# A change to a kernel

A Trainium2 kernel in raw Bass. Each change is traced through the code before it is run; then its result is given, and at the end why.

## The inputs

From the reference program:

~~~python
D_MODEL = 1024
BATCH = 1
SEQ = 256
DEPTH = 2
RMS_EPS = 1e-6
Q_BLOCK = 128
NEG_INF = -1e30
T5_BUCKETS = 32
T5_MAX_EXACT = T5_BUCKETS // 2
T5_MAX_DISTANCE = 1024
DIFF_HEADS = 4
DIFF_HEAD_DIM = 64
DIFF_QK_WIDTH = DIFF_HEADS * 2 * DIFF_HEAD_DIM
DIFF_V_WIDTH = DIFF_HEADS * 2 * DIFF_HEAD_DIM
MOBA_HEADS = 4
MOBA_HEAD_DIM = 128
MOBA_BLOCK = 256
MOBA_TOPK = 3
MOBA_Q_CHUNK = 32
MOBA_WIDTH = MOBA_HEADS * MOBA_HEAD_DIM
MLA_HEADS = 8
MLA_Q_RANK = 256
MLA_KV_RANK = 128
MLA_NOPE_DIM = 64
MLA_ROPE_DIM = 32
MLA_V_DIM = 64
MLA_WIDTH = MLA_HEADS * MLA_V_DIM
ROPE_THETA = 10000.0
N_BRANCH = 3
BRANCH_WIDTH = 512
N_BIAS_HEADS = DIFF_HEADS + MOBA_HEADS
D_FF = 4 * D_MODEL
IN_SPLITS = (DIFF_QK_WIDTH, DIFF_QK_WIDTH, DIFF_V_WIDTH,
             MOBA_WIDTH, MOBA_WIDTH, MOBA_WIDTH,
             MLA_Q_RANK, MLA_KV_RANK, MLA_ROPE_DIM,
             N_BRANCH * D_MODEL)
IN_OFFSETS = tuple(sum(IN_SPLITS[:i + 1]) for i in range(len(IN_SPLITS) - 1))
def setup_inputs(seed=0):
    out = dict(first_inputs(seed))
    for name, value in second_inputs(seed + 1).items():
        if name != "x":
            out[name + "_2"] = value
    return out
def setup_inputs(seed=0):
    import zlib
    import numpy as np
    out = dict(_drawn_inputs(seed))
    spreads = {}
    factors = {'mla_q_norm': 6.193,
     'mla_kv_norm': 3.008,
     'dn_a_log_2': 5.673,
     'dn_norm_2': 64.0,
     'rk_w2_2': 8.0,
     'rk_a0_2': 4.594,
     'rk_k_k_2': 24.247,
     'rk_k_a_2': 9.051,
     'rk_ln_w_2': 64.0,
     'rk_ln_b_2': 64.0,
     'hy_conv_b_2': 8.0,
     'hy_ffn_b1_2': 7.375,
     'hy_ffn_b2_2': 5.408,
     'hy_ffn_b3_2': 5.146,
     'hy_ffn_freq_2': 8.0,
     'hy_deltas_2': 5.603,
     'ple_norm_2': 4.477,
     'ln_g_2': 4.058,
     'ln_b_2': 3.922}
    for name, (base, spread) in spreads.items():
        noise = np.random.default_rng([zlib.crc32(name.encode()), seed]).standard_normal(out[name].shape)
        drawn = base * np.exp(spread * noise) if base else spread * noise
        out[name] = jnp.asarray(drawn.astype(out[name].dtype))
    for name, factor in factors.items():
        out[name] = (out[name] * factor).astype(out[name].dtype)
    return out
~~~

## The kernel

This version passes the check below. Parts that the changes do not touch are left out, as marked.

~~~python
import math
import numpy as np
import concourse.bass as bass
from concourse import mybir
from concourse.alu_op_type import AluOpType as ALU
FP32 = mybir.dt.float32
FP32R = mybir.dt.float32r
INT32 = mybir.dt.int32
ACT = mybir.ActivationFunctionType
AX = mybir.AxisListType
P = 128
S = 256
# ... lines 13 to 53 left out
def const_tables():
# ... lines 55 to 68 left out
    for d, (incl, strict) in enumerate((((c >= p), (c > p)), ((c <= p), (c < p)))):
        out[f"rk_mask{d}"] = np.concatenate([-1.0 * strict, incl, strict, incl], 1)
        out[f"diagonal{d}"] = strict & block
        for b in LEVELS:
            m = (p // (2 * b) == c // (2 * b)) & (c // b % 2 == 1) & (p // b % 2 == 0)
            out[f"level{d}_{b}"] = m if d == 0 else m.T
# ... lines 75 to 167 left out
class Kernel:
    def __init__(self, nc, dram, table_at, table_words, counts):
# ... lines 170 to 188 left out
        self.bank_use, self.turn, self.ring = [None] * 8, 0, 8
        self.slots_at = self.top
        self.cut = [self.take_parts(f"weights{j}", PIECE) for j in range(SLOTS)]
# ... lines 192 to 205 left out
    def take_parts(self, name, *dims):
        n = int(np.prod(dims))
        parts = []
        for part in ("high", "low"):
            self.top = -(-self.top // 8) * 8 + n
            assert self.top <= self.words
            parts.append(split(self.words_at(self.top - n, n, FP32R, f"{name}_{part}"), *dims))
# ... lines 213 to 220 left out
    def claim(self, *use, bank=None):
        if bank is None:
            bank = self.turn % self.ring
# ... lines 224 to 257 left out
        before = [q for q in range(p % SLOTS, p, SLOTS) if self.pieces[q] is not None]
# ... lines 259 to 321 left out
    def token_major(self, use, pieces, xT, n, ready):
        T = self.T
        banks = [self.claim(*use, t) for t in range(TT)]
        k0, kt = 0, sum(m for _, m in pieces)
# ... lines 326 to 341 left out
    def token_tile(self, use, pieces, t, xT, n, ready, last):
        T = self.T
        for half in range(len(pieces)):
            parts = pieces[half]
            b, k0, kt = self.claim(*use, half, t), 0, sum(m for _, m in parts)
# ... lines 347 to 435 left out
class FirstPlaces:
    def __init__(self, k, x):
# ... lines 438 to 471 left out
        self.scores = [take(SCORE_W) for _ in range(4)]
        self.probsT = [take(SCORE_W) for _ in range(2)]
        k.top = max(k.top, low_end)
        gates = [take(2, S) for _ in range(4)]
# ... lines 476 to 479 left out
        self.u = [take(2, S) for _ in range(2)]
# ... lines 481 to 487 left out
def first_pieces(k):
# ... lines 489 to 496 left out
    for l in range(DEPTH):
# ... lines 498 to 509 left out
        for f in FILL_ORDER + LAST_BRANCH:
            if isinstance(f, int):
                k.columns(("gate", l, f), wi, GATE_IN + f * S)
# ... lines 513 to 685 left out
def gate_tensor(k, f, l, n):
    T = k.T
    b = k.claim("gate", l, n, bank=6 + n % 2)
    p, w = k.weights(("gate", l, n), KT, S)
# ... lines 690 to 695 left out
    ins.then_inc(*T("gate", l, n))
# ... lines 697 to 714 left out
def filling(gate, branch, k, f, l):
    for step in FILL_ORDER:
        yield from gate(k, f, l, step) if isinstance(step, int) else branch(k, f, l, *step)
def attention_tensor(k, f, l):
    nc, T, table = k.nc, k.T, k.table
    k.ring = 6
    fill = filling(gate_tensor, branch_tensor, k, f, l)
# ... lines 722 to 775 left out
    for _ in fill:
        pass
    for g, half in LAST_BRANCH:
        for _ in branch_tensor(k, f, l, g, half):
            pass
    k.ring = 8
# ... lines 782 to 841 left out
def first_normed_vector(k, f, tag, weight_loaded, *ready, pieces=0):
# ... lines 843 to 853 left out
    for _ in range(pieces):
# ... lines 855 to 865 left out
        at, cut = t * D + half * WB, slice(half * WB, (half + 1) * WB)
# ... lines 867 to 884 left out
        at, cut = t * D + half * WB, slice(half * WB, (half + 1) * WB)
        nc.vector.scalar_tensor_tensor(x[:, t, cut], f.flat_junk[:, at:at + WB], stats[:, 6 + t:7 + t], x[:, t, cut],
                                       ALU.mult, ALU.add).then_inc(*V("added_to_x", *tag, t, half))
def projections_vector(k, f, l):
    nc, V, stats = k.nc, k.V, f.stats
    if l == 0:
        first_normed_vector(k, f, ("mix", l), ("pre_loaded", l), ("x_loaded",), pieces=1)
        for _ in range(AHEAD - 1):
# ... lines 893 to 996 left out
def branch_vector(k, f, l, g, half):
# ... lines 998 to 1000 left out
    for m0 in (0, 2):
        tile = 4 * half + m0
        gate, mix = f.gates[4 * g + tile // 2], f.mixT[:, tile:tile + 2, :]
        V.wait_ge(("branch", l, g, half, m0), ("gate_made", l, 4 * g + tile // 2))
        nc.vector.tensor_tensor(gate if g else mix, split(k.bank("branch", l, g, half, m0), 2, S), gate, ALU.mult
                                ).then_inc(*V("free", "branch", l, g, half, m0))
        yield
def attention_vector(k, f, l):
    nc, V, stats = k.nc, k.V, f.stats
    fill = filling(gate_vector, branch_vector, k, f, l)
# ... lines 1011 to 1028 left out
    def steps(count):
        for _ in range(count):
# ... lines 1031 to 1098 left out
    for _ in fill:
        pass
    last_branch_vector(k, f, l)
def last_branch_vector(k, f, l):
    nc, V = k.nc, k.V
    for g, half in LAST_BRANCH:
# ... lines 1105 to 1107 left out
        for m0, tile in enumerate(tiles):
            gate = f.gates[4 * g + tile // 2]
            V.wait_ge(("branch", l, g, half, 2 * m0), ("gate_made", l, 4 * g + tile // 2))
            nc.vector.tensor_tensor(gate, split(k.bank("branch", l, g, half, 2 * m0), 2, S), gate, ALU.mult
# ... lines 1112 to 1176 left out
def first_normed_scalar(k, f, tag, *ready, pieces=0):
# ... lines 1178 to 1182 left out
    for _ in range(pieces):
# ... lines 1184 to 1188 left out
        cut, n = slice(half * WB, (half + 1) * WB), 48 + 2 * t + half
# ... lines 1190 to 1206 left out
def projections_scalar(k, f, l):
    nc, A, stats = k.nc, k.A, f.stats
    if l == 0:
        first_normed_scalar(k, f, ("mix", l), ("x_loaded",), pieces=1)
        for _ in range(AHEAD - 1):
# ... lines 1212 to 1265 left out
def gate_scalar(k, f, l, n):
# ... lines 1267 to 1270 left out
    A.wait_ge(("gate", l, n))
# ... lines 1272 to 1277 left out
    nc.scalar.activation(f.gates[n], split(k.bank("gate", l, n), 2, S), ACT.Tanh, scale=0.5).then_inc(*A("free", "gate", l, n))
# ... lines 1279 to 1289 left out
def attention_scalar(k, f, l):
    nc, A = k.nc, k.A
    fill = filling(gate_scalar, branch_scalar, k, f, l)
# ... lines 1293 to 1301 left out
    def steps(count):
        for _ in range(count):
# ... lines 1304 to 1341 left out
    for _ in fill:
        pass
    for g, half in LAST_BRANCH:
        for _ in branch_scalar(k, f, l, g, half):
            pass
# ... lines 1347 to 1380 left out
def gate_gpsimd(k, f, l, n):
    nc, G = k.nc, k.G
    G.wait_ge(("free", "gate", l, n))
    nc.gpsimd.tensor_scalar(f.gates[n], f.gates[n], 0.5, 0.5, ALU.mult, ALU.add).then_inc(*G("gate_made", l, n))
def branch_gpsimd(k, f, l, g, half):
# ... lines 1386 to 1388 left out
    for m0 in (0, 2):
        tile = 4 * half + m0
        gate, mix = f.gates[4 * g + tile // 2], f.mixT[:, tile:tile + 2, :]
        G.wait_ge(("free", "branch", l, g, half, m0), G)
        nc.gpsimd.tensor_tensor(mix, mix, gate, ALU.add).then_inc(*G("added", l, g, tile))
class ClosePlaces:
    def __init__(self, k, i, x, mixed, hT, free_at):
# ... lines 1396 to 1399 left out
        self.gate = take(TT, D)
# ... lines 1401 to 1464 left out
    cut = slice(half * WB, (half + 1) * WB)
# ... lines 1466 to 1473 left out
def centred_vector(k, i, c, t):
    nc, V = k.nc, k.V
    V.wait_ge(V, ("close_rows", i))
    nc.vector.scalar_tensor_tensor(c.gate[:, t, :], c.x[:, t, :], c.stats[:, 14 + t:15 + t], c.rows[:, 0, :], ALU.add, ALU.mult
                                   ).then_inc(*V())
def layer_normed_vector(k, i, c, t):
# ... lines 1480 to 1482 left out
    for half in range(2):
        cut = slice(half * WB, (half + 1) * WB)
        nc.vector.scalar_tensor_tensor(c.x[:, t, cut], c.gate[:, t, cut], stats[:, 18 + t:19 + t], c.rows[:, 1, cut], ALU.mult, ALU.add
                                       ).then_inc(*V("layer_normed", i, t, half))
def close_vector(k, i, c, meanwhile=None):
# ... lines 1488 to 1531 left out
    for half in range(2):
        cut = slice(half * WB, (half + 1) * WB)
        for t in CLOSE_ORDER[i]:
            V.wait_ge(("free", "ple_gate", i, half, t), V)
            nc.vector.tensor_tensor(c.gate[:, t, cut], c.gate[:, t, cut], c.e[:, t, cut], ALU.mult).then_inc(*V())
            V.wait_ge(V)
            nc.vector.tensor_tensor(x[:, t, cut], x[:, t, cut], c.gate[:, t, cut], ALU.add).then_inc(*V("closed_half", i, half, t))
# ... lines 1539 to 1543 left out
def close_scalar(k, i, c, meanwhile=None):
# ... lines 1545 to 1566 left out
        cut = slice(half * WB, (half + 1) * WB)
# ... lines 1568 to 1575 left out
    for half in range(2):
        cut = slice(half * WB, (half + 1) * WB)
        for t in CLOSE_ORDER[i]:
            A.wait_ge(("ple_gate", i, half, t))
            nc.scalar.activation(c.gate[:, t, cut], k.bank("ple_gate", i, half, t), ACT.Sigmoid).then_inc(*A("free", "ple_gate", i, half, t))
# ... lines 1581 to 1590 left out
class EvenPlaces:
    def __init__(self, k, x):
# ... lines 1593 to 1599 left out
        self.raw = [take(2, S + 4) for _ in range(2)]
# ... lines 1601 to 1607 left out
        X, NX, XT, masked = (take(8, P) for _ in range(4))
# ... lines 1609 to 1623 left out
        self.silu_dn = take(TT, WB)
# ... lines 1625 to 1631 left out
        self.silu_rk = split(k.words_at(raw_at, TT * WB), TT, WB)
# ... lines 1633 to 1640 left out
        self.kkT, self.bT, self.tmp = (take(4, S) for _ in range(3))
# ... lines 1642 to 1655 left out
def even_pieces(k):
# ... lines 1657 to 1661 left out
    k.by_rows(("silu", "dn"), w_in, DN_GATE_IN)
    for n in range(7):
        k.columns(("shifted", n), w_in, RK_IN + n * S)
    k.by_rows(("silu", "rk"), w_in, RK_GATE_IN)
    close_pieces(k, 0)
    for half in range(2):
        k.hold(("w_out_2", 0, 0, half), ("o", "rk", 0, TT - 1), ("decayed", 1))
def even_sync(k, e):
# ... lines 1670 to 1682 left out
    k.load_beyond(("silu", "rk", 1))
# ... lines 1684 to 1687 left out
class Filler:
    def __init__(self, *steps):
        self.steps = chain(*steps)
    def __call__(self, n=1):
        for _ in range(n):
            next(self.steps, None)
    def finish(self):
        for _ in self.steps:
            pass
def silu_tensor(k, e, which):
    T = k.T
    banks = [k.claim("silu", which, t, bank=6 + t) for t in range(TT)]
    for half in range(2):
        p, w = k.weights(("silu", which, half), KT // 2, WB)
        for t in range(TT):
            for kk in range(KT // 2):
                ins = k.product(banks[t], [part[:, half * KT // 2 + kk, t * P:(t + 1) * P] for part in e.hT],
                                [part[:, kk, :] for part in w], half + kk == 0, half == 1 and kk == KT // 2 - 1)
            ins.then_inc(*(T("silu", which, t) if half else T()))
            if t == TT - 1:
                T.same("used", p)
            yield
def shifted_tensor(k, e):
    T = k.T
    for n in range(7):
        b = k.claim("shifted", n, bank=6 + n % 2)
        p, w = k.weights(("shifted", n), KT, S)
        for j in range(2 * KT):
            m, kk = j // KT, j % KT
            ins = k.product(b[:, m * S:(m + 1) * S], [part[:, kk, m * P:(m + 1) * P] for part in w],
                            [part[:, kk, :] for part in e.hT], kk == 0, kk == KT - 1)
            if j in (5, 10):
                yield
        ins.then_inc(*T("shifted", n))
        T.same("used", p)
        yield
# ... lines 1724 to 1738 left out
    nc, T = k.nc, k.T
    n = sel.shape[1]
    sums = e.stats[:, 88:88 + TT * 4 * n]
    yield
    b = k.claim("l2", *tag)
    T.wait_ge(("squares", *tag))
    for t in range(TT):
        for j in range(4):
            at = (t * 4 + j) * n
            ins = nc.tensor.matmul(b[:, at:at + n], squares[:, j, t * P:(t + 1) * P], sel, start=True, stop=True)
    ins.then_inc(*T("l2", *tag))
    yield
    yield
    rows = P // n
    for t in range(TT):
        b = k.claim("l2_rows", *tag, t)
        T.wait_ge(("l2_scale", *tag))
        for j in range(4):
            for q in range(n):
                at = (t * 4 + j) * n + q
                ins = nc.tensor.matmul(b[q * rows:(q + 1) * rows, j * P:(j + 1) * P], sums[:, at:at + 1].to_broadcast([P, rows]),
                                       k.table("ident"), start=True, stop=True)
        ins.then_inc(*T("l2_rows", *tag, t))
def tokens_tensor(k, tag, src, fill, *ready):
    for t in range(TT):
        four_transposes(k, ("tokens", *tag, t), lambda j: src[:, j, t * P:(t + 1) * P], *ready)
    fill()
def row_groups(d):
    return [range(4 * g, 4 * g + 4) for g in (range(4) if d == 0 else range(3, -1, -1))]
def rows_tensor(k, e, v, tag, d):
    nc, T = k.nc, k.T
    select = split(k.table("select"), BLOCK, P)
    for g, rows in enumerate(row_groups(d)):
        b = k.claim("rows", *tag, g)
        T.wait_ge(("compact", *tag))
        for j, row in enumerate(rows):
            ins = nc.tensor.matmul(b[:, j * P:(j + 1) * P], select[:, row, :], v.compact.rearrange("p a b -> p (a b)"), start=True, stop=True)
        ins.then_inc(*T("rows", *tag, g))
def level_tensor(k, e, v, tag, i):
    X, XT, NX, masked = v.X, v.XT, v.NX, v.masked
    for g in range(2):
        four_tensor(k, ("nx", *tag, i, g), lambda j: masked[:, 4 * g + j, :], lambda j: X[:, 4 * g + j, :],
                    ("masked", *tag, i), ("x", *tag, i, g))
    for g in range(2):
        if i == 0:
            four_tensor(k, ("xnx", *tag, i, g), lambda j: XT[:, 4 * g + j, :], lambda j: NX[:, 4 * g + j, :],
                        ("free", "nx", *tag, i, g), ("xt", *tag, i, g))
        four_tensor(k, ("xnxT", *tag, i, g), lambda j: NX[:, 4 * g + j, :], lambda j: XT[:, 4 * g + j, :],
                    ("free", "nx", *tag, i, g), ("xt", *tag, i, g))
def halves_in_order(d):
    lo, hi = slice(0, 64), slice(64, P)
    return (lo, hi) if d == 0 else (hi, lo)
def solve_tensor(k, v, tag, inv, which, rhs, U, work, width, fill, *ready):
    nc, T = k.nc, k.T
    first, then = halves_in_order(tag[1])
    whole = slice(0, P)
    steps = ((v.XT, rhs, whole, whole, ready), (v.masked, U, first, then, [("solved", *tag, 0)]),
             (v.XT, work, then, then, [("solved", *tag, 1)]))
    for j, (mats, right, rows, out, wait) in enumerate(steps):
        b = k.claim("solve", *tag, j)
        T.wait_ge(("xt", *inv, 2, 0), ("xt", *inv, 2, 1), ("masked", *inv, 2), *wait)
        for i, u in enumerate(which):
            ins = nc.tensor.matmul(b[out, i * width:(i + 1) * width], mats[rows, u, out], right[rows, i, :], start=True, stop=True)
        ins.then_inc(*T("solve", *tag, j))
        fill()
def even_tensor(k, e):
    nc, T, table = k.nc, k.T, k.table
    k.turn_tensor(("even_xT",), e.x, KT, lambda t, g: [("added_to_x", "mlp", DEPTH - 1, t, g // 4)])
    h_ready = k.turned("even_xT")
    for part in range(3):
# ... lines 1809 to 1815 stand in the diff
        fill()
    for _ in l2_tensor(k, e, ("k",), squares, table("ones")[:, 0:1]):
        fill()
    tokens_tensor(k, ("k",), e.qkvT[:, 1], fill, ("l2_done", "k"))
# ... lines 1820 to 1835 stand in the diff
        b = k.claim(name, d)
        T.wait_ge(("g_ready",))
        nc.tensor.matmul(b[:, 0:8], left, g, start=True, stop=True).then_inc(*T(name, d))
    fill()
    for c in range(TT):
        four_tensor(k, ("decay", d, c), lambda h: g[:, c, h:h + 1].to_broadcast([P, P]), lambda h: incl)
    fill()
    fill(2)
    for c in range(TT):
        cut = slice(c * P, (c + 1) * P)
        for right, name in ((0, "AT"), (1, "NT")):
# ... lines 1847 to 1858 stand in the diff
    state = lambda h: e.state[:, h * P:(h + 1) * P]
    for step in range(TT):
        c = step if d == 0 else TT - 1 - step
        cut, tag = slice(c * P, (c + 1) * P), ("dn", d, step)
        if step:
            four_tensor(k, ("kS", *tag), lambda h: e.qkvT[:, 1, h, cut], state, ("state", "dn", d))
        fill()
        solve_tensor(k, e.inverse_dn, tag, inv, range(4 * c, 4 * c + 4), rhs4, U4, work4, P, fill, ("rhs", *tag))
        four_tensor(k, ("o", *tag), lambda h: e.AT[:, 4 * c + h, :], lambda h: U4[:, h, :], ("solved", *tag, 2))
        if step == 0:
            fill()
            four_tensor(k, ("kU", *tag), lambda h: e.k_tok[:, c, h * P:(h + 1) * P], lambda h: work4[:, h, :], ("tailed", *tag))
            fill()
        else:
            four_tensor(k, ("qS", *tag), lambda h: e.qkvT[:, 0, h, cut], state)
def w_lora_tensor(k, e, d):
    nc, T = k.nc, k.T
    rows, row = slice(64 * d, 64 * d + 64), slice(64 + 32 * d, 65 + 32 * d)
    for t in range(TT):
        b = k.claim("w_lora", d, t)
        T.wait_ge(("lora_tanh",))
        nc.tensor.matmul(b, e.loraT[rows, 0, t * P:(t + 1) * P], e.lora[rows, 0, :], start=True, stop=False)
        nc.tensor.matmul(b, k.table("ones")[row, :], e.lora[row, 1, :], start=False, stop=True).then_inc(*T("w_lora", d, t))
def w_sums_tensor(k, e, d, pairs):
    nc, T, middle = k.nc, k.T, k.table("middle")
    for m in pairs:
        b = k.claim("w_sums", d, m)
        T.wait_ge(("w_made", d))
        left = [e.cur[:, t, m * P:(m + 1) * P] for t in range(TT)]
        for t in range(TT):
            nc.tensor.matmul(b[:, t * W_SUMS:(t + 1) * W_SUMS], left[t], middle[:, 0:W_SUMS], start=True, stop=True)
        nc.tensor.matmul(b[:, 2 * W_SUMS:2 * W_SUMS + 1], left[0], middle[:, P:P + 1], start=True, stop=False)
        nc.tensor.matmul(b[:, 2 * W_SUMS:2 * W_SUMS + 1], left[1], middle[:, P + 1:P + 2], start=False, stop=True
                         ).then_inc(*T("w_sums", d, m))
def prepared_tensor(k, e):
    nc, T, table = k.nc, k.T, k.table
    for m0 in (0, 2):
        b = k.claim("a_lora", m0)
        T.wait_ge(("shifted_done", 6))
        for j in range(2):
            ins = nc.tensor.matmul(b[:, j * S:(j + 1) * S], e.lora[0:LORA, 1, (m0 + j) * P:(m0 + j + 1) * P], e.loraT[0:LORA, 1, :],
                                   start=True, stop=True)
        ins.then_inc(*T("a_lora", m0))
    yield
    yield
    yield
    yield from l2_tensor(k, e, ("kk",), e.tmp, table("head_sel"))
    w_lora_tensor(k, e, 0)
    yield
    tokens_tensor(k, ("rk_v",), e.rkvT[:, 2], lambda n=1: None)
    yield
    b = k.claim("bonus")
    T.wait_ge(("bonus_terms",))
    for t in range(TT):
        for m in range(4):
            ins = nc.tensor.matmul(b[:, 8 * t + 2 * m:8 * t + 2 * m + 2], e.tmp[:, m, t * P:(t + 1) * P], table("head_sel"),
                                   start=True, stop=True)
    ins.then_inc(*T("bonus"))
    w_sums_tensor(k, e, 0, (0, 1))
    yield
    w_sums_tensor(k, e, 0, (2, 3))
    w_lora_tensor(k, e, 1)
    yield
    yield
    yield
    for h in range(0, RK_HEADS, 2):
        matrices_tensor(k, e, 0, range(h, h + 2))
        yield
def rwkv_tensor(k, e):
    for n in range(len(RK_UNITS) + 1):
        if 0 < n < len(RK_UNITS):
            matrices_tensor(k, e, n, range(0, 4))
        if n:
            level_tensor(k, e, e.inverse_rk[(n - 1) % 2], ("rk", *RK_UNITS[n - 1]), 0)
        if 0 < n < len(RK_UNITS):
            matrices_tensor(k, e, n, range(4, RK_HEADS))
        if n:
            level_tensor(k, e, e.inverse_rk[(n - 1) % 2], ("rk", *RK_UNITS[n - 1]), 1)
            pair_sums_tensor(k, e, n - 1, "a_sums")
        if n < len(RK_UNITS):
            rows_tensor(k, e, e.inverse_rk[n % 2], ("rk", *RK_UNITS[n]), RK_UNITS[n][0])
# ... lines 1940 to 1945 left out
def matrices_tensor(k, e, n, heads):
# ... lines 1947 to 1949 left out
    cut, tag = slice(c * P, (c + 1) * P), ("rk", d, step)
# ... lines 1951 to 1958 left out
def pair_sums_tensor(k, e, n, name):
# ... lines 1960 to 1962 left out
    cut, tag = slice(c * P, (c + 1) * P), ("rk", d, step)
# ... lines 1964 to 1966 left out
    T.wait_ge(("M_masked", *tag), ("tokens_done", "rk_v", 0), ("tokens_done", "rk_v", 1), *([("state", "rk", d)] if step else []),
# ... lines 1968 to 1983 left out
def solved_tensor(k, e, n):
# ... lines 1985 to 1987 left out
    cut, tag = slice(c * P, (c + 1) * P), ("rk", d, step)
    heads = lambda a: split(a, 8, 64)
    turn = lambda: k.turn_tensor(("mixedT", 0), e.mixed, KT, [None, [("mixed_done", 1)]], 1)
    fill = second_calls(turn if n == len(RK_UNITS) - 1 else lambda: None)
# ... lines 1992 to 2006 left out
def silu_vector(k, ahead=True):
    for half in range(2):
        if ahead:
            k.low_of_next()
        yield
        yield
def shifted_vector(k, e):
    nc, V = k.nc, k.V
    for n in range(7):
        k.low_of_next()
        yield
        yield
        part, m0, r = n // 2, 2 * (n % 2), e.raw[n % 2]
        for j in range(2):
            rows = P if part < 3 or j == 0 else LORA
            f = 4 * part + m0 + j
            y = (e.rkvT[:, part, m0 + j, :] if part < 3 else e.loraT[:, j, :])[0:rows, :]
            rr = r[0:rows, j, :]
            V.wait_ge(("free", "shifted", n))
            for side, at in ((0, 1), (1, 3)):
                if side:
                    V.wait_ge(V)
                nc.vector.scalar_tensor_tensor(y, rr[:, at:at + S], e.mu[0:rows, side, f:f + 1], y, ALU.mult, ALU.add).then_inc(*V())
        V.same("shifted_done", n)
        yield
# ... lines 2032 to 2048 left out
        cut = slice(t * P, (t + 1) * P)
# ... lines 2050 to 2070 left out
def substitute_vector(k, v, tag, d, between=()):
    nc, V = k.nc, k.V
    X, XT, inner, terms = v.X, v.XT, v.inner, v.terms
    done = 0
    for g, rows in enumerate(row_groups(d)):
        V.wait_ge(("free", "rows", *tag, g))
        for j in rows if d == 0 else reversed(rows):
            if j == (0, BLOCK - 1)[d]:
                continue
            upto = slice(0, j + 1) if d == 0 else slice(j, BLOCK)
            V.wait_ge(V)
            nc.vector.tensor_tensor(terms[:, :, upto], inner[:, :, upto], v.rows[:, upto, :, j].rearrange("p k u -> p u k"), ALU.mult
                                    ).then_inc(*V())
            V.wait_ge(V)
            nc.vector.tensor_reduce(inner[:, :, j:j + 1], terms[:, :, upto], AX.X, ALU.add, negate=True).then_inc(*V())
            done += 1
            for column, step in between:
                if column == done:
                    step()
    V.wait_ge(V)
    nc.vector.tensor_tensor(XT.rearrange("p u (b c) -> p u b c", c=BLOCK), inner.unsqueeze(2).to_broadcast([P, 8, P // BLOCK, BLOCK]),
                            split(k.table("same"), P // BLOCK, BLOCK).unsqueeze(1).to_broadcast([P, 8, P // BLOCK, BLOCK]), ALU.mult
                            ).then_inc(*V("xt", *tag, 0, 0))
    V.same("xt", *tag, 0, 1)
    V.wait_ge(V)
    nc.vector.transpose(X.rearrange("p a b -> p (a b)"), XT.rearrange("p a b -> p (a b)")).then_inc(*V("x", *tag, 0, 0))
    V.same("x", *tag, 0, 1)
def level_mask_vector(k, v, tag, NT, d, i):
    nc, V = k.nc, k.V
    V.wait_ge(*([("nx", *tag, i - 1, 1)] if i else []))
    nc.vector.tensor_tensor(v.masked, NT, k.table(f"level{d}_{LEVELS[i]}").unsqueeze(1).to_broadcast([P, 8, P]), ALU.mult
                            ).then_inc(*V("masked", *tag, i))
def level_vector(k, v, tag, i):
    nc, V = k.nc, k.V
    for g in range(2):
        for name, use, dst in (("x", "xnx", v.X), ("xt", "xnxT", v.XT))[i:]:
            part = dst[:, 4 * g:4 * g + 4]
            V.wait_ge((use, *tag, i, g))
            nc.vector.tensor_tensor(part, part, split(k.bank(use, *tag, i, g), 4, P), ALU.subtract).then_inc(*V("free", use, *tag, i, g))
            V.same(name, *tag, i + 1, g)
def solve_vector(k, tag, U, n, width, fill):
    nc, V = k.nc, k.V
    fill()
    fill()
    V.wait_ge(("solve", *tag, 2))
    rows = halves_in_order(tag[1])[1]
    nc.vector.tensor_tensor(U[rows], U[rows], split(k.bank("solve", *tag, 2)[:, 0:n * width], n, width)[rows], ALU.subtract
                            ).then_inc(*V("solved", *tag, 2))
    V.same("free", "solve", *tag, 2)
    fill()
def even_vector(k, e):
    nc, V, table = k.nc, k.V, k.table
    stats = e.stats
    for r in e.raw:
        V.wait_ge(V)
        nc.vector.memset(r.rearrange("p a b -> p (a b)"), 0.0).then_inc(*V())
    V.same("raw_zeroed", 0)
    k.turn_vector(("even_xT",), e.hT, KT)
    for part in range(3):
        for m0 in (0, 2):
            k.low_of_next()
            r = e.raw[m0 // 2]
            V.wait_ge(("free", "conv", part, m0), ("even_loaded",))
            for tap in (0, 1, 3, 4):
                V.wait_ge(V)
                for j in range(2):
                    f, y = 4 * part + m0 + j, e.qkvT[:, part, m0 + j, :]
                    nc.vector.scalar_tensor_tensor(y, r[:, j, tap:tap + S], e.cw[:, tap, f:f + 1], y, ALU.mult, ALU.add).then_inc(*V())
            V.same("conv_done", part, m0)
# ... lines 2140 to 2146 stand in the diff
        fill()
    ea, z, ex = e.gate_columns()[:3]
    nc.vector.scalar_tensor_tensor(ex, z, -1.0, z, ALU.mult, ALU.min).then_inc(*V("minus_abs"))
    for _ in l2_vector(k, e, ("k",), e.qkvT[:, 1], None, table("ones")[:, 0:1], 1.0):
        fill()
    delta_gates_vector(k, e)
    tokens_vector(k, ("k",), e.k_tok, fill)
    tokens_vector(k, ("v",), e.v_tok, fill)
    delta_vector(k, e, 0, fill)
    fill.finish()
    fill = Filler(prepared_vector(k, e))
    delta_vector(k, e, 1, fill)
    fill.finish()
    rwkv_vector(k, e)
    V.same("mixer_done", 0, "V")
def gate_delta_vector(k, e, t):
    nc, V = k.nc, k.V
    V.wait_ge(("free", "silu", "dn", t))
    gate = split(e.silu_dn[:, t, :], 4, P)
    nc.vector.tensor_tensor(gate, gate, e.dn_norm.unsqueeze(1).to_broadcast([P, 4, P]), ALU.mult).then_inc(*V())
def normed_delta_vector(k, e, t):
    nc, V = k.nc, k.V
    sums, scale = e.stats[:, 4 * t:4 * t + 4], e.stats[:, 8 + 4 * t:12 + 4 * t]
    o = e.o_dn[:, t, :]
    V.wait_ge(("delta_squares", t))
    nc.vector.tensor_scalar(scale, sums, 1.0 / P, EPS_RMS, ALU.mult, ALU.add).then_inc(*V("variance", "o_dn", t))
    yield
    V.wait_ge(("deviation", "o_dn", t))
    nc.vector.reciprocal(scale, scale).then_inc(*V("delta_scale", t))
    yield
    V.wait_ge(("delta_scaled", t))
    nc.vector.tensor_tensor(o, o, e.silu_dn[:, t, :], ALU.mult).then_inc(*V())
def delta_sums_vector(k, e):
    nc, V = k.nc, k.V
    ea, z = e.gate_columns()[:2]
    for t in range(TT):
        V.wait_ge(("beta_made", t))
        nc.vector.tensor_tensor(z[:, t, :], k.bank("ab", t)[:, 0:8], e.dt_bias, ALU.add).then_inc(*V("free", "ab", t))
    V.wait_ge(V)
def delta_gates_vector(k, e):
    nc, V = k.nc, k.V
    ea, z, ex, big, ser = e.gate_columns()
    V.wait_ge(("a_exp",))
    nc.vector.tensor_scalar(ea, ea, -1.0, None, ALU.mult).then_inc(*V())
    V.wait_ge(("log_made",))
    nc.vector.tensor_scalar(ser, ex, -0.25, 1.0 / 3.0, ALU.mult, ALU.add).then_inc(*V())
    for constant in (-0.5, 1.0):
        V.wait_ge(V)
        nc.vector.tensor_tensor(ser, ser, ex, ALU.mult).then_inc(*V())
        V.wait_ge(V)
        nc.vector.tensor_scalar(ser, ser, constant, None, ALU.add).then_inc(*V())
    V.wait_ge(V)
    nc.vector.tensor_tensor(ser, ser, ex, ALU.mult).then_inc(*V())
    V.wait_ge(V)
    nc.vector.tensor_scalar(ex, ex, 0.02, None, ALU.is_lt).then_inc(*V())
    nc.vector.tensor_tensor(ser, ser, big, ALU.subtract).then_inc(*V())
    V.wait_ge(V)
    nc.vector.tensor_tensor(ser, ser, ex, ALU.mult).then_inc(*V())
    V.wait_ge(V)
    nc.vector.tensor_tensor(big, big, ser, ALU.add).then_inc(*V())
    V.wait_ge(V)
    nc.vector.scalar_tensor_tensor(big, z, 0.0, big, ALU.max, ALU.add).then_inc(*V())
    V.wait_ge(V)
    nc.vector.tensor_tensor(e.g_beta[:, 0], big, ea.unsqueeze(1).to_broadcast([P, TT, 8]), ALU.mult).then_inc(*V("g_ready"))
def delta_vector(k, e, d, fill):
    nc, V, table = k.nc, k.V, k.table
    incl, strict = k.inclusive(d), k.strict(d)
    beta, decay, NT = e.beta(d), e.decay, e.NT
    Gc, tail, eG = (e.dn_column(j) for j in (5, 6, 7))
# ... lines 2216 to 2242 left out
    inv, v = ("dn", d), e.inverse_dn
# ... lines 2244 to 2252 left out
    for step in range(TT):
        c = step if d == 0 else TT - 1 - step
        tag = ("dn", d, step)
# ... lines 2256 to 2270 left out
        if d and step:
            next(normed, None)
            fill.finish()
            compact_vector(k, e.inverse_rk[0], ("rk", *RK_UNITS[0]), e.M[0][:, :, 0, :], 0, V)
# ... lines 2275 to 2295 left out
def prepared_vector(k, e):
    nc, V, table = k.nc, k.V, k.table
    kkT, bT, tmp = e.kkT, e.bT, e.tmp
    V.wait_ge(("shifted_done", 6), *[("used", k.piece[("shifted", n)]) for n in (5, 6)])
# ... lines 2300 to 2329 left out
def rwkv_vector(k, e):
# ... lines 2331 to 2336 left out
    for n in range(len(RK_UNITS) + 1):
        tag, v = ("rk", *RK_UNITS[n - 1]), e.inverse_rk[(n - 1) % 2]
# ... lines 2339 to 2345 left out
        if 0 < n < len(RK_UNITS):
            masked_vector(k, e, n, range(4, RK_HEADS))
            compact_vector(k, e.inverse_rk[n % 2], ("rk", *RK_UNITS[n]), e.M[n % 2][:, :, 0, :], RK_UNITS[n][0], V)
# ... lines 2349 to 2357 left out
        if n < len(RK_UNITS):
            substitute_vector(k, e.inverse_rk[n % 2], ("rk", *RK_UNITS[n]), RK_UNITS[n][0],
                              [(11, solved)] if n else [(1, more_of_delta), (8, more_of_delta)])
            level_mask_vector(k, e.inverse_rk[n % 2], ("rk", *RK_UNITS[n]), e.M[n % 2][:, :, 0, :], RK_UNITS[n][0], 0)
            if n == 0:
                more_of_delta()
                for _ in decay:
                    pass
        else:
            for _ in normed[1]:
                pass
# ... lines 2369 to 2374 left out
    for t in (1, 0):
        for _ in normed[t]:
            pass
def normed_heads_vector(k, e, t):
# ... lines 2379 to 2390 left out
    V.wait_ge(V, ("new_state", "rk", 1, 0))
# ... lines 2392 to 2409 left out
    V.wait_ge(V, ("free", "silu", "rk", t))
    nc.vector.tensor_tensor(o, o, e.silu_rk[:, t, :], ALU.mult).then_inc(*V("mixed_done", t))
# ... lines 2412 to 2424 left out
def masked_vector(k, e, n, heads):
    nc, V = k.nc, k.V
    tag, d = ("rk", *RK_UNITS[n]), RK_UNITS[n][0]
    if n < 2:
        V.wait_ge(V)
    else:
        V.wait_ge(("o", "rk", *RK_UNITS[n - 2]))
# ... lines 2432 to 2436 left out
def summed_vector(k, e, n):
    nc, V = k.nc, k.V
    d, step = RK_UNITS[n]
    tag = ("rk", d, step)
# ... lines 2441 to 2447 left out
    if step == 0:
# ... lines 2449 to 2454 left out
        V.same("state", "rk", d)
def silu_scalar(k, e, which, dst, *ready):
    nc, A = k.nc, k.A
    for half in range(2):
        if which == "dn":
            k.high_of_next()
        yield
        yield
    for t in range(TT):
        A.wait_ge(("silu", which, t), *ready)
        nc.scalar.activation(dst[:, t, :], k.bank("silu", which, t), ACT.Silu).then_inc(*A("free", "silu", which, t))
def shifted_scalar(k, e):
    nc, A = k.nc, k.A
    for n in range(7):
        k.high_of_next()
        yield
        yield
        A.wait_ge(("shifted", n), ("shifted_done", n - 2) if n >= 2 else ("conv_done", 2, 2 * n))
        part, m0, b = n // 2, 2 * (n % 2), split(k.bank("shifted", n), 2, S)
        nc.scalar.activation(e.raw[n % 2][:, :, 2:2 + S], b, ACT.Copy).then_inc(*A())
        if n == 0:
            A.wait_ge(("mu_made",))
        for j in range(2):
            rows, f = P if part < 3 or j == 0 else LORA, 4 * part + m0 + j
            y = (e.rkvT[:, part, m0 + j, :] if part < 3 else e.loraT[:, j, :])[0:rows, :]
            nc.scalar.activation(y, b[0:rows, j, :], ACT.Copy, scale=e.mu_c[0:rows, f:f + 1]
                                 ).then_inc(*A(*(("free", "shifted", n) if j else ())))
        yield
def l2_scalar(k, e, tag, n):
    nc, A = k.nc, k.A
    sums = e.stats[:, 88:88 + TT * 4 * n]
    yield
    yield
    A.wait_ge(("l2_variance", *tag))
    nc.scalar.activation(sums, sums, ACT.Sqrt).then_inc(*A("l2_deviation", *tag))
    yield
def tokens_scalar(k, tag, dst, fill):
    nc, A = k.nc, k.A
    A.wait_ge(("tokens", *tag, 1))
    nc.scalar.activation(dst[:, 1, :], k.bank("tokens", *tag, 1), ACT.Copy).then_inc(*A("free", "tokens", *tag, 1))
    A.same("tokens_done", *tag, 1)
    fill()
def rows_scalar(k, v, tag, d):
    nc, A = k.nc, k.A
    for g, rows in enumerate(row_groups(d)):
        A.wait_ge(("rows", *tag, g))
        nc.scalar.activation(v.rows[:, rows[0]:rows[0] + 4].rearrange("p k u c -> p (k u c)"), k.bank("rows", *tag, g), ACT.Copy
                             ).then_inc(*A("free", "rows", *tag, g))
def level_scalar(k, v, tag, i):
    nc, A = k.nc, k.A
    for g in range(2):
        A.wait_ge(("nx", *tag, i, g))
        nc.scalar.activation(v.NX[:, 4 * g:4 * g + 4], split(k.bank("nx", *tag, i, g), 4, P), ACT.Copy).then_inc(*A("free", "nx", *tag, i, g))
def normed_delta_scalar(k, e, t):
    nc, A = k.nc, k.A
    A.wait_ge(("delta_out", 1, t))
    for h in range(4):
        cut = slice(h * P, (h + 1) * P)
        nc.scalar.activation(e.squares[:, cut], e.o_dn[:, t, cut], ACT.Square, accum_out=e.stats[:, 4 * t + h:4 * t + h + 1]).then_inc(*A())
    A.same("delta_squares", t)
    yield
    k.rstd_scalar(("o_dn", t), e.stats[:, 8 + 4 * t:12 + 4 * t])
    yield
    A.wait_ge(("delta_scale", t))
    for h in range(4):
        cut = slice(h * P, (h + 1) * P)
        nc.scalar.activation(e.o_dn[:, t, cut], e.o_dn[:, t, cut], ACT.Copy, scale=e.stats[:, 8 + 4 * t + h:9 + 4 * t + h]).then_inc(*A())
    A.same("delta_scaled", t)
def solve_scalar(k, tag, U, work, n, width, fill):
    nc, A = k.nc, k.A
    for j, dst, rows in ((0, U, slice(0, P)), (1, work, halves_in_order(tag[1])[1])):
        A.wait_ge(("solve", *tag, j))
        nc.scalar.activation(dst[rows], split(k.bank("solve", *tag, j)[:, 0:n * width], n, width)[rows], ACT.Copy
                             ).then_inc(*A("solved", *tag, j))
        A.same("free", "solve", *tag, j)
        fill()
    fill()
def even_scalar(k, e):
    nc, A, table = k.nc, k.A, k.table
    A.wait_ge(("layer_done", DEPTH - 1))
    k.turn_scalar(("even_xT",), e.hT, KT)
    squares = split(e.squares, 4, S)
    for part in range(3):
        for m0 in (0, 2):
            k.high_of_next()
            A.wait_ge(("conv", part, m0), ("conv_done", part - 1, m0) if part else ("raw_zeroed", 0))
            b = split(k.bank("conv", part, m0), 2, S)
            nc.scalar.activation(e.raw[m0 // 2][:, :, 2:2 + S], b, ACT.Copy).then_inc(*A())
            if part + m0 == 0:
                A.wait_ge(("even_loaded",))
            for j in range(2):
                f = 4 * part + m0 + j
                nc.scalar.activation(e.qkvT[:, part, m0 + j, :], b[:, j, :], ACT.Copy, scale=e.cw[:, 2, f:f + 1]
                                     ).then_inc(*A(*(("free", "conv", part, m0) if j else ())))
            if (part, m0) == (2, 0):
                A.wait_ge(A)
# ... lines 2551 to 2558 stand in the diff
        A.wait_ge(("ab", t))
        nc.scalar.activation(e.g_beta[:, 1, t, :], k.bank("ab", t)[:, 8:16], ACT.Sigmoid).then_inc(*A("beta_made", t))
    for _ in l2_scalar(k, e, ("q",), 1):
        fill()
    A.wait_ge(("l2", "q"))
    nc.scalar.activation(squares, e.qkvT[:, 1], ACT.Square).then_inc(*A("squares", "k"))
    ea, z, ex, big, ser = e.gate_columns()
    nc.scalar.activation(ea, e.a_log, ACT.Exp).then_inc(*A("a_exp"))
    A.wait_ge(("minus_abs",))
    nc.scalar.activation(ex, ex, ACT.Exp).then_inc(*A())
    A.wait_ge(A)
    nc.scalar.activation(big, ex, ACT.Ln, bias=1.0).then_inc(*A("log_made"))
    for _ in l2_scalar(k, e, ("k",), 1):
        fill()
    tokens_scalar(k, ("k",), e.k_tok, fill)
    tokens_scalar(k, ("v",), e.v_tok, fill)
    delta_scalar(k, e, 0, fill)
    fill.finish()
    second = decay_scalar(k, e, 1)
    fill = Filler(prepared_scalar(k, e, second))
    delta_scalar(k, e, 1, fill)
    fill.finish()
    rwkv_scalar(k, e, second)
    A.same("mixer_done", 0, "A")
def delta_scalar(k, e, d, fill):
    nc, A = k.nc, k.A
    Gc, tail, eG = (e.dn_column(j) for j in (5, 6, 7))
    U4, work4 = (split(a, 4, P) for a in (e.U, e.work))
    A.wait_ge(("free", "Gsum", d))
    nc.scalar.activation(tail, tail, ACT.Exp).then_inc(*A())
    nc.scalar.activation(eG, Gc, ACT.Exp).then_inc(*A("eG", d))
    fill()
    fill()
    A.wait_ge(("free", "decay", d, 1))
    nc.scalar.activation(e.decay, e.decay, ACT.Exp).then_inc(*A("decay_exp", d))
    fill(2)
    fill(2 if d else 3)
    rows_scalar(k, e.inverse_dn, ("dn", d), d)
# ... lines 2597 to 2602 stand in the diff
            next(normed, None)
        fill()
        solve_scalar(k, tag, U4, work4, 4, P, fill)
        if step == 0:
            fill()
            A.wait_ge(("kU", *tag))
            nc.scalar.activation(e.state, k.bank("kU", *tag), ACT.Copy).then_inc(*A("free", "kU", *tag))
            A.same("state", "dn", d)
            if d:
                normed = normed_delta_scalar(k, e, c)
                next(normed)
            fill()
            if d:
                next(normed)
def prepared_scalar(k, e, second):
    nc, A = k.nc, k.A
    A.wait_ge(("shifted_done", 6), *[("used", k.piece[("shifted", n)]) for n in (5, 6)])
    nc.scalar.activation(e.loraT[:, 0, :], e.loraT[:, 0, :], ACT.Tanh).then_inc(*A("lora_tanh"))
    for m0 in (0, 2):
        A.wait_ge(("a_lora", m0))
        for j in range(2):
            nc.scalar.activation(e.bT[:, m0 + j, :], k.bank("a_lora", m0)[:, j * S:(j + 1) * S], ACT.Sigmoid,
                                 bias=e.a0[:, m0 + j:m0 + j + 1]).then_inc(*A("a_made", m0 + j))
        A.same("free", "a_lora", m0)
    yield
    yield
    yield
    yield from l2_scalar(k, e, ("kk",), 2)
    yield
    tokens_scalar(k, ("rk_v",), e.v_rk, lambda n=1: None)
    yield from decay_scalar(k, e, 0)
    next(second)
def rwkv_scalar(k, e, decay):
    nc, A = k.nc, k.A
    no_fill = lambda n=1: None
    for n in range(len(RK_UNITS) + 1):
        tag, v = ("rk", *RK_UNITS[n - 1]), e.inverse_rk[(n - 1) % 2]
        for i in range(len(LEVELS) - 1):
            if n:
                level_scalar(k, v, tag, i)
            if n == len(RK_UNITS) and i == 0:
                k.rstd_scalar(("o_rk", 1), e.stats[:, 80:88])
        delta = normed_delta_scalar(k, e, 0) if n == 0 else iter(())
        next(delta, None)
        if n < len(RK_UNITS):
            rows_scalar(k, e.inverse_rk[n % 2], ("rk", *RK_UNITS[n]), RK_UNITS[n][0])
        for _ in delta:
            pass
        for _ in decay if n == 0 else ():
            pass
        if n:
            turn = second_calls(lambda: k.turn_scalar(("mixedT", 0), e.close.hT, KT, 1)) if n == len(RK_UNITS) else no_fill
            solve_scalar(k, tag, split(e.U, 8, 64), split(e.work, 8, 64), 8, 64, turn)
            if tag[2] == 0:
                for name, dst in (("db", e.db_tok), ("dk", e.dk_tok)):
                    A.wait_ge((name, *tag))
                    nc.scalar.activation(dst, k.bank(name, *tag), ACT.Copy).then_inc(*A("free", name, *tag))
        if n == len(RK_UNITS) - 1:
            k.high_up_to(("w_out_2", 0, 0, 1))
        elif n == len(RK_UNITS):
            k.high_up_to(("w_out_2", 0, 1, 1))
    k.rstd_scalar(("o_rk", 0), e.stats[:, 80:88])
def decay_scalar(k, e, d):
    nc, A = k.nc, k.A
    for t in range(TT):
        A.wait_ge(("w_lora", d, t), *([("w_sums", 0, 3)] if d else []))
        nc.scalar.activation(e.cur[:, t, :], k.bank("w_lora", d, t), ACT.Sigmoid).then_inc(*A("free", "w_lora", d, t))
    A.same("w_made", d)
    yield
    sums = lambda m, part: split(k.bank("w_sums", d, m)[:, 0:2 * W_SUMS], TT, W_SUMS)[:, :, part]
    before, upto = slice(0, P), slice(1, W_SUMS)
# ... lines 2674 to 2676 left out
    for m0 in (0, 2):
        pair = range(m0, m0 + 2)
        for m in pair:
            A.wait_ge(("w_sums", d, m), ("qS", "dn", 1, 1) if d else ("bonus",))
# ... lines 2681 to 2691 left out
def level_gpsimd(k, v, tag, NT, d, i):
    nc, G = k.nc, k.G
    G.wait_ge(("nx", *tag, i - 1, 1) if i else ("NT_made", *tag))
    nc.gpsimd.tensor_tensor(v.masked, NT, k.table(f"level{d}_{LEVELS[i]}").unsqueeze(1).to_broadcast([P, 8, P]), ALU.mult
                            ).then_inc(*G("masked", *tag, i))
def even_gpsimd(k, e):
    for d in range(2):
        for i in range(len(LEVELS)):
            level_gpsimd(k, e.inverse_dn, ("dn", d), e.NT, d, i)
    k.G.same("mixer_done", 0, "G")
class OddPlaces:
    def __init__(self, k, x, even_close):
# ... lines 2704 to 2713 left out
        self.H = [take(2, 5, WB) for _ in range(HY_ORDER)]
# ... lines 2715 to 3026 left out
    nc, V, mag, cut = k.nc, k.V, o.mag[n][hf], HALVES[hf]
# ... lines 3028 to 3043 left out
    nc, V, cut = k.nc, k.V, HALVES[hf]
# ... lines 3045 to 3066 left out
    nc, V, cut = k.nc, k.V, HALVES[hf]
# ... lines 3068 to 3218 left out
        cut = slice(half * WB, (half + 1) * WB)
# ... lines 3220 to 3281 left out
~~~

## The check

Each version is built for the chip and then run in the instruction-level simulator with its race detector on. The run must end, and the outputs must be finite and agree with the reference within bounds. A version can fail by a data race, a semaphore race, a deadlock, NaN or inf, wrong values, a read of memory that it has not written, or a refusal by the build. The simulator fills memory that was never written with NaN and refuses most reads of bytes that still belong to an earlier tile.

## Change 1, to the kernel above

~~~diff
--- before.py
+++ after.py
@@ -1809,7 +1809,7 @@
         for m0 in (0, 2):
             k.pair(("conv", part, m0), ("conv", part, m0), e.hT, h_ready)
     k.ring = 6
-    fill = Filler(silu_tensor(k, e, "dn"), shifted_tensor(k, e), silu_tensor(k, e, "rk"))
+    fill = Filler(silu_tensor(k, e, "dn"), shifted_tensor(k, e))
     k.token_major(("ab",), [(("ab",), KT)], e.hT, DN_AB, h_ready)
     squares = split(e.squares, 4, S)
     for _ in l2_tensor(k, e, ("q",), squares, table("ones")[:, 0:1]):
@@ -1820,16 +1820,15 @@
     tokens_tensor(k, ("v",), e.qkvT[:, 2], fill, ("conv_silu", 2, 2))
     delta_tensor(k, e, 0, fill)
     fill.finish()
-    k.ring = 8
-    fill = Filler(prepared_tensor(k, e))
-    delta_tensor(k, e, 1, fill)
+    fill, gate = Filler(prepared_tensor(k, e)), Filler(silu_tensor(k, e, "rk"))
+    delta_tensor(k, e, 1, fill, gate)
     fill.finish()
     rwkv_tensor(k, e)
     for t in CLOSE_ORDER[0]:
         if t == 0:
             k.turn_tensor(("mixedT", 0), e.mixed, KT, [[("mixed_done", t)] for t in range(TT)], t)
         w_out_tensor(k, 0, e.close, t)
-def delta_tensor(k, e, d, fill):
+def delta_tensor(k, e, d, fill, gate=None):
     nc, T, table = k.nc, k.T, k.table
     incl, g, beta = k.inclusive(d), e.g(d), e.beta(d)
     for name, left in (("Gc", incl), ("Gsum", table("ones"))):
@@ -1847,12 +1846,18 @@
             four_tensor(k, (name, d, c), lambda h: e.qkvT[:, 1, h, cut], lambda h: e.qkvT[:, right, h, cut], ("l2_done", "k"))
         four_tensor(k, ("beta", d, c), lambda h: beta[:, c, h:h + 1].to_broadcast([P, P]), lambda h: table("ident"))
         if d:
+            gate()
             fill()
     inv = ("dn", d)
     if d == 0:
         fill(3)
+    else:
+        gate()
     rows_tensor(k, e, e.inverse_dn, inv, d)
     fill(4 if d else 5)
+    if d:
+        gate.finish()
+        k.ring = 8
     for i in range(len(LEVELS) - 1):
         level_tensor(k, e, e.inverse_dn, inv, i)
     rhs4, U4, work4 = (split(a, 4, P) for a in (e.rhs, e.U, e.work))
@@ -2140,7 +2145,7 @@
     nc.vector.tensor_tensor(e.mu_c, e.mu[:, 0, :], e.mu[:, 1, :], ALU.add).then_inc(*V())
     V.wait_ge(V)
     nc.vector.tensor_scalar(e.mu_c, e.mu_c, -1.0, 1.0, ALU.mult, ALU.add).then_inc(*V("mu_made"))
-    fill = Filler(silu_vector(k), shifted_vector(k, e), silu_vector(k, False))
+    fill = Filler(silu_vector(k), shifted_vector(k, e))
     k.low_of_next()
     delta_sums_vector(k, e)
     for _ in l2_vector(k, e, ("q",), e.qkvT[:, 0], None, table("ones")[:, 0:1], P ** -0.5):
@@ -2551,8 +2556,7 @@
                 nc.scalar.activation(squares, e.qkvT[:, 0], ACT.Square).then_inc(*A("squares", "q"))
             A.wait_ge(("conv_done", part, m0))
             nc.scalar.activation(e.qkvT[:, part, m0:m0 + 2, :], e.qkvT[:, part, m0:m0 + 2, :], ACT.Silu).then_inc(*A("conv_silu", part, m0))
-    fill = Filler(silu_scalar(k, e, "dn", e.silu_dn), shifted_scalar(k, e),
-                  silu_scalar(k, e, "rk", e.silu_rk, ("shifted_done", 5), ("shifted_done", 6)))
+    fill = Filler(silu_scalar(k, e, "dn", e.silu_dn), shifted_scalar(k, e))
     k.high_of_next()
     A.wait_ge(("even_loaded",))
     for t in range(TT):
@@ -2597,6 +2601,9 @@
     fill(4 if d else 5)
     for i in range(len(LEVELS) - 1):
         level_scalar(k, e.inverse_dn, ("dn", d), i)
+    if d:
+        for _ in silu_scalar(k, e, "rk", e.silu_rk, ("shifted_done", 5), ("shifted_done", 6)):
+            pass
     for step in range(TT):
         c, tag = step if d == 0 else TT - 1 - step, ("dn", d, step)
         if d and step:
~~~

### Trace

1. The diff, in order.
   - `even_tensor`, first hunk: `silu_tensor(k, e, "rk")` leaves the direction-0 filler. It uses banks 6 and 7, `e.hT` and two weight pieces.
   - Second hunk: `k.ring = 8` before direction 1 goes. `gate = Filler(silu_tensor(k, e, "rk"))` is passed to `delta_tensor(k, e, 1, fill, gate)`.
   - `delta_tensor`: for `d == 1`, `gate()` runs in each trip over `c` and once before `rows_tensor`. After `fill(4)`, `gate.finish()` and `k.ring = 8` run, ahead of the levels.
   - `even_vector`: `silu_vector(k, False)` is dropped.
   - `even_scalar`: `silu_scalar(... "rk" ...)` is dropped from the filler.
   - `delta_scalar`: for `d == 1`, the whole rk `silu_scalar` runs after the `level_scalar` loop and before the step loop.

2. Vector hunk. With `ahead=False`, `silu_vector` reaches only its bare `yield`s, so it issues no instruction and no `low_of_next`. Removing it removes no wait and no increment. The rk branch of `silu_scalar` likewise skips `k.high_of_next()` because of `if which == "dn"`. Piece preparation therefore keeps its count: two calls for dn and seven for shifted, on each engine. This closes.

3. The gate generator. `silu_tensor` yields once per half, so there are two yields.
   - Trip `c = 0`: `gate()` claims banks 6 and 7 (`bank=6 + t`), then issues half 0 with start true on the first product.
   - Trip `c = 1`: it issues half 1 and increments `T("silu", "rk", 0)` and `T("silu", "rk", 1)`.
   - The third `gate()` and `gate.finish()` find nothing left; `next(self.steps, None)` makes that harmless.

   `gate=None` in direction 0 is never called, since every call stands under `if d` or the `else` of `if d == 0`.

4. Could the ring hand out bank 6 or 7 while the two halves accumulate? `bank = self.turn % self.ring` with ring 6 gives 0 to 5 only. The ring stays 6 from before the direction-0 filler to `gate.finish()`. The group open in banks 6 and 7 across other products is therefore untouched. The last explicit users are shifted 6 (bank 6) and shifted 5 (bank 7), freed by `A(... ("free", "shifted", n) ...)` in the direction-0 filler. This closes for the group itself.

5. Memory of the gate. `e.silu_rk` lies over `raw_at`, the place of `raw`: 2 × 2 × 260 = 1040 words against 2 × 512 = 1024. The moved `silu_scalar` still waits on `("shifted_done", 5), ("shifted_done", 6)`, so the raw rows are read out first. The reader in `normed_heads_vector` waits on `("free", "silu", "rk", t)`. Whether a direction-1 buffer lies over `e.hT`, which is now read later, stands in left-out lines; nothing is concluded from it.

6. Who frees banks 6 and 7 after the ring widens? The rk product's bank is released only by `A("free", "silu", which, t)`, on the activation in `silu_scalar`. In the new scalar program that activation comes after
   `for i in range(len(LEVELS) - 1): level_scalar(k, e.inverse_dn, ("dn", d), i)`.
   Tensor, meanwhile, sets `k.ring = 8` just before its own `level_tensor` loop. Does a level product need bank 6 or 7 before Scalar gets past that loop?

7. The number of levels. `solve_tensor` waits for `("xt", *inv, 2, 0)` and `("masked", *inv, 2)`. `level_vector` names its result `i + 1`, so the levels run for `i = 0` and `i = 1`, and `len(LEVELS) - 1` is 2.

8. The claims of `level_tensor`, taking one claim per `four_tensor` (its four 128-column fp32 outputs fill one 2 KiB bank):
   - i = 0: 1 `nx` g0, 2 `nx` g1, 3 `xnx` g0, 4 `xnxT` g0, 5 `xnx` g1, 6 `xnxT` g1.
   - i = 1: 7 `nx` g0, 8 `nx` g1, 9 `xnxT` g0, 10 `xnxT` g1.

   No filler call stands between them. Eight consecutive turns modulo 8 name every bank once, whatever `turn` was at the start. So both 6 and 7 are named among claims 1 to 8, that is, no later than `nx` of i = 1, g = 1.

9. What Scalar needs before the release. Its loop runs `A.wait_ge(("nx", *tag, i, g))` four times, the last for i = 1, g = 1, which is claim 8. Only then does it reach `A.wait_ge(("silu", "rk", 0), ...)` and the increment of `("free", "silu", "rk", 0)`.

   Example with `turn % 8 == 0` at the first level claim: claims 1 to 6 take banks 0 to 5, and claim 7 (`nx`, i = 1, g = 0) takes bank 6. It must wait for `("free", "silu", "rk", 0)`. Scalar waits for that same `nx` in `level_scalar(…, 1)`.

   Example with `turn % 8 == 6`: claim 1, `nx` i = 0 g = 0, already needs bank 6, and Scalar's first level wait never ends. At the other extreme, `turn % 8 == 1` puts bank 6 at claim 6 and bank 7 at claim 7, both ahead of claim 8.

10. Can anything else break the loop? The Trainium skill says each engine has its own instruction stream and synchronizes only through semaphores, and that the ScalarE queue is strict FIFO; the later activation cannot pass the earlier waits. Tensor's matmuls start and complete in program order, so `nx` cannot pass the blocked claim either. Vector and GpSimd never free the silu banks: `level_vector` frees only `xnx` and `xnxT`.

    The body of `claim` past its first lines is left out. Still, `bank_use` and the `("free", …)` increments written for each use show that a reused bank waits for its previous user's release. Without such a wait, the level product would overwrite gate sums not yet read.

11. Did the old order have the same loop? There `silu_scalar` for rk sat in Scalar's direction-0 filler, and `fill.finish()` came before direction 1. Both frees were therefore issued before any ring-8 claim could need them. The move past the levels is what closes the cycle.

12. Remaining places. The later solve, `kU` and `qS` claims come after the levels and are never reached. The weight pieces for rk keep their `T.same("used", p)`, now later in the Tensor stream.

13. Weighing. The cycle is certain for every value of `turn`: Tensor stops at a level claim on bank 6 or 7, waiting for Scalar's gate activation. Scalar stops in `level_scalar`, waiting for an `nx` at or after that claim. A possible overlay on `e.hT` is unseen and ranks below it. The forecast is that the build or the simulator meets a deadlock in direction 1 of the delta part.

Verdict before the run: it deadlocks (chance of passing: 4 in 100).

### Result

The version deadlocked.

~~~text
DeadlockException: Deadlock detected!
simulate(): machine quiescent with 31 timeline(s) still parked — deadlock:
  core 0 I-10865: parked on SemWait { wait: SyncWait { sync_type: semaphore, id: 102, ant_name: Some("scalar_done"), wait_mode: sem_ge_imm, wait_value: Some(796), wait_reg: None }, receive_overhead_ns: 12 }
  core 0 I-12272: parked on SemWait { wait: SyncWait { sync_type: semaphore, id: 100, ant_name: Some("tensor_done"), wait_mode: sem_ge_imm, wait_value: Some(448), wait_reg: None }, receive_overhead_ns: 7 }
  core 0 I-13100: parked on SemWait { wait: SyncWait { sync_type: semaphore, id: 100, ant_name: Some("tensor_done"), wait_mode: sem_ge_imm, wait_value: Some(446), wait_reg: None }, receive_overhead_ns: 8 }
[cut]
~~~

## Trying a fix

Step 9 of the trace found this cycle. The wait for scalar_done 796 fits Tensor's claim needing the rk gate's release; tensor_done 446 and 448 fit level consumers, including Scalar. The cut message does not name their engines. Scalar must release banks 6 and 7 before its level waits.

~~~diff
--- before.py
+++ after.py
@@ -2600,9 +2600,9 @@
     rows_scalar(k, e.inverse_dn, ("dn", d), d)
     fill(4 if d else 5)
-    for i in range(len(LEVELS) - 1):
-        level_scalar(k, e.inverse_dn, ("dn", d), i)
     if d:
         for _ in silu_scalar(k, e, "rk", e.silu_rk, ("shifted_done", 5), ("shifted_done", 6)):
             pass
+    for i in range(len(LEVELS) - 1):
+        level_scalar(k, e.inverse_dn, ("dn", d), i)
     for step in range(TT):
         c, tag = step if d == 0 else TT - 1 - step, ("dn", d, step)
~~~

Both gate halves precede `rows_tensor` in Tensor's program, so the moved `silu_scalar` waits on nothing from the levels. Its two activations free banks 6 and 7 before Scalar enters `level_scalar`, and ring 8 may then name them. The raw rows stay guarded by `shifted_done`. The main remaining risk is a left-out overlay on `e.hT` or a weight slot, now read during direction 1; that keeps the forecast below certainty. Chance of passing: 80 in 100.

The patched version passed the check.

The pass confirms that Scalar's earlier release ends the cycle; the patched version was not run on a chip. The patch cures the fault, giving up Scalar's level copies ahead of the gate activation. "Both gate halves precede `rows_tensor`" is false: half 1 of tile 1 comes in `gate.finish()`, after it, yet before the levels. "Scalar must release" is too strong: by the printed code, `k.ring = 8` after the levels would also end the cycle (not run).

## Why change 1 failed

The deciding rule is that a bank's release must not stand, in one engine's queue, behind a wait for work queued after the next claim of that bank. It follows from the code and the Trainium skill's overview and PSUM pages: engines synchronize only through semaphores, and ScalarE is strict FIFO. A chip with the same waits would hang too (not run). Before the change, both releases stood in Scalar's direction-0 filler, ahead of all its direction-1 level waits.

The trace in hindsight. Steps 8 and 9 decided it: ten level claims, the first eight covering all banks, against Scalar's four `nx` waits ahead of the release.

Step 9 is false in calling `turn % 8 == 1` "the other extreme": start 7 puts bank 7 at claim 1 and bank 6 at claim 8, and start 0 puts bank 6 at claim 7 and bank 7 at claim 8. The conclusion stands, because the first of the two banks blocks, at claim 7 at the latest.

Step 3 is false on the yields: the `yield` of `silu_tensor` stands inside `for t in range(TT)`, so there are four, not two. The three `gate()` calls issue half 0 of both tiles and half 1 of tile 0, and `gate.finish()` issues half 1 of tile 1, so neither the third call nor the finish finds nothing left. The conclusion stands, because all of it still precedes `k.ring = 8`.

Step 5 left the life of `e.hT` open on left-out lines; the patched version, with the same tensor order, passed. Step 10 inferred `claim`'s wait from `bank_use`; the timeline parked on `scalar_done` agrees with it.

To carry over. When a bank's release moves later in one engine's program, or a claim that can reuse the bank moves earlier in another's, count the claims up to the first that can reuse that bank, and check that no wait ahead of the release needs work queued behind that claim.
